# A change to a kernel

A Trainium2 kernel in raw Bass. Each change is traced through the code before it is run; then its result is given, and at the end why.

## The inputs

From the reference program:

~~~python
D_MODEL = 1024
BATCH = 1
SEQ = 256
DEPTH = 2
HEAD_DIM = 64
DIL_PATTERNS = ((128, 1), (512, 4), (2048, 16))
DIL_HEADS = 4
N_DIL_SUB = DIL_HEADS * len(DIL_PATTERNS)
DIL_QKV = N_DIL_SUB * HEAD_DIM
DIL_OUT = DIL_HEADS * HEAD_DIM
DIL_BLOCK = 64
WIN_HALF = 128
WIN_BLOCK = 128
WIN_Q = D_MODEL
WIN_Q_HEADS = WIN_Q // HEAD_DIM
WIN_KV_HEADS = 4
WIN_KV = WIN_KV_HEADS * HEAD_DIM
N_BRANCH = 2
SPLITS = (DIL_QKV, 2 * DIL_QKV, 3 * DIL_QKV,
          3 * DIL_QKV + WIN_Q, 3 * DIL_QKV + WIN_Q + WIN_KV, 3 * DIL_QKV + WIN_Q + 2 * WIN_KV)
IN_COLS = 3 * DIL_QKV + WIN_Q + 2 * WIN_KV + N_BRANCH * D_MODEL
N_EXPERTS = 16
CAPACITY_FACTOR = 2
D_EXPERT = 1024
RMS_EPS = 1e-6
NEG_INF = -1e30
N_MIXERS = 2
EPS = 1e-6
MEM_LEN = 256
MIX_WIDTH = D_MODEL
MEM_HEADS = 4
MEM_HEAD_DIM = 64
MEM_WIDTH = MEM_HEADS * MEM_HEAD_DIM
SEQ_WIDTH = MIX_WIDTH - MEM_WIDTH
A_HEAD_DIM = 64
A_HEADS = SEQ_WIDTH // A_HEAD_DIM
A_KV_RANK = 256
IDX_HEADS = 8
IDX_DIM = 64
Q_BLOCK = 128
def setup_inputs(seed=0):
    out = dict(first_inputs(seed))
    for name, value in second_inputs(seed + 1).items():
        if name != "x":
            out[name + "_2"] = value
    return out
def setup_inputs(seed=0):
    import zlib
    import numpy as np
    out = dict(_drawn_inputs(seed))
    spreads = {}
    factors = {'mem_norm_2': 8.0,
     'ffn_norm_2': 8.0,
     'a_kv_norm_2': 2.77,
     'b_conv_b_2': 9.134,
     'peer_u_2': 2.906,
     'b_d_skip_2': 3.565,
     'b_out_norm_2': 4.943}
    for name, (base, spread) in spreads.items():
        noise = np.random.default_rng([zlib.crc32(name.encode()), seed]).standard_normal(out[name].shape)
        drawn = base * np.exp(spread * noise) if base else spread * noise
        out[name] = __import__('jax').numpy.asarray(drawn.astype(out[name].dtype))
    for name, factor in factors.items():
        out[name] = (out[name] * factor).astype(out[name].dtype)
    return out
~~~

## The kernel

This version passes the check below. Parts that the changes do not touch are left out, as marked.

~~~python
from contextlib import ExitStack
import concourse.bass as bass
from concourse import mybir
F32 = mybir.dt.float32
U32 = mybir.dt.uint32
ALU = mybir.AluOpType
ACT = mybir.ActivationFunctionType
AX_X = mybir.AxisListType.X
P = 128
NEG = -1.0e30
LOW = -3.0e38
PF = {}
# ... lines 13 to 15 left out
    at = 0
# ... lines 17 to 19 left out
        PF[name] = (at, at + n)
        at += n
    PF["all"] = (0, at)
    at = 0
# ... lines 24 to 28 left out
    at = 0
# ... lines 30 to 53 left out
class Lane:
    def __init__(self, e, done, at, in_order):
        self.e, self.done, self.at, self.n, self.in_order, self.met = e, done, at, 0, in_order, {}
    def wait_ge(self, sem, value):
        if value > self.met.get(id(sem), 0):
            self.met[id(sem)] = value
            self.e.wait_ge(sem, value)
    def did(self, inst, *names):
        inst.then_inc(self.done, 1)
        self.n += 1
        for name in names:
            self.at.put(name, self.done, self.n)
        if self.in_order:
            self.wait_ge(self.done, self.n)
    def land(self, inst, sem, count, name=None):
        inst.then_inc(sem, 16)
        count[id(sem)] = count.get(id(sem), 0) + 16
        if name:
            self.at.put(name, sem, count[id(sem)])
# ... lines 73 to 75 left out
    def take(self, name):
        k = self.order.pop(0)
        before, self.held[k] = self.held.get(k), name
        self.order.append(k)
        return k, before
# ... lines 81 to 88 left out
def program(nc, I, out):
    ctx = ExitStack()
    with ctx:
        def sb(name, shape, dt=F32):
# ... lines 93 to 95 left out
        Y = sb("Y", [P, 2, 1024])
        HT = sb("HT", [P, 8, 256])
        wbuf = sb("wbuf", [P, 7, 4096])
        co = sb("co", [P, CO["all"][1]])
        pf = sb("pf", [P, PF["all"][1]])
        X = sb("X", [P, 2, 1024])
# ... lines 102 to 108 left out
        tensor_done, vector_done, scalar_done, pool_done = (sem(n) for n in (
            "tensor_done", "vector_done", "scalar_done", "pool_done"))
        tile_landed = [sem(f"tile_landed{k}") for k in range(7)]
        rows_landed = [sem(f"rows_landed{k}") for k in range(12)]
        near_landed = [sem(f"near_landed{k}") for k in range(2)]
# ... lines 114 to 120 stand in the diff
        place, shape, in_spare = {}, {}, {}
        def C(name):
            return co[:, CO[name][0]:CO[name][1]]
        ident = C("ident")
        def gain(name, c):
            return pf[:, PF[name][0] + c:PF[name][0] + c + 1]
# ... lines 127 to 131 left out
        def small(a, n):
            return sm[:, a:a + n]
        def ps(job):
            return PS[place[job]]
# ... lines 136 to 143 left out
        def drain(steps):
            for _ in steps:
# ... lines 146 to 157 stand in the diff
        GT = arv(7680, 11776, "p (c t) -> p c t", c=16)
        OAT = arv(15622, 16134, "p (c t) -> p c t", c=2)
# ... lines 160 to 164 left out
        HE = HT[:, :, :].rearrange("p c (t e) -> p c e t", e=2)
# ... lines 166 to 169 left out
        def mixer_jobs():
            jobs = []
# ... lines 172 to 185 left out
        def seven(l):
            jobs = [(job, f"w{w}", a) for job, w, kind, a, _ in mixer_jobs()[3:9]]
# ... lines 188 to 276 left out
        PT = arv(2048, 3072, "p (g t) -> p g t", g=4)
        XE = arv(3072, 7168, "p (g c n) -> p g c n", g=4, c=8)
        SI = arv(7168, 9216, "p (k n) -> p k n", k=2)
        AT = arv(9216, 11264, "p (k c n) -> p k c n", k=2, c=8)
        YE = arv(11264, 12288)
# ... lines 282 to 294 left out
        gb = arv(15360, 16384)
# ... lines 296 to 318 left out
        def mem_units(p, l, QM, tiles):
            mx, nm, den = small(208, 8), small(216, 8), small(224, 8)
            us = []
            for hp in range(2):
                for i in range(tiles):
# ... lines 324 to 336 left out
                    last = i == tiles - 1
# ... lines 338 to 429 left out
        def wtile(name):
            k, nk, n = shape[name]
            return wbuf[:, k, 0:nk * n].rearrange("p (k n) -> p k n", k=nk)
        def sync_program(S):
            count, tiles = {}, Ring(7)
            def load_parts(name, src, nk, n):
                k, before = tiles.take(name)
                if before:
                    S.wait_ge(*at[f"{before}.used"])
                shape[name] = (k, nk, n)
                S.land(S.e.dma_start(wbuf[:, k, 0:nk * n], src), tile_landed[k], count, name)
# ... lines 441 to 444 left out
            def table(name, src, n, k, before):
                if before:
                    S.wait_ge(*at[f"{before}.used"])
                S.land(S.e.dma_start(cbuf[:, k, 0:n], src), table_landed[k], count, name)
            def row(name, key):
                a, b = PR[key]
                S.land(S.e.dma_start(gb, I["pr"][0:1, a:b].to_broadcast([P, b - a])), landed["row"], count, name)
            def mixer_tiles(l):
                W = I["w_in"][l]
                def tile_of(j):
                    if j == 0:
                        k, before = tiles.take(f"m{l}.w0")
                        if before:
                            S.wait_ge(*at[f"{before}.used"])
# ... lines 459 to 500 left out
            def expert_tiles(l):
# ... lines 502 to 521 left out
                            else:
                                load_chunk(f"x{l}.{n}{g}.w{c}", W, l, g, c)
# ... lines 524 to 529 stand in the diff
                        S.wait_ge(*at["x1.xe3.1"])
                        S.land(S.e.dma_start(Y[:, :, :], I["mem_2"][0].rearrange("(i p) n -> p i n", p=P)),
                               landed["mem"], count, "mem.in")
                        row("row.final", "final")
                    if l and g > 1:
# ... lines 535 to 541 stand in the diff
            S.land(S.e.dma_start(X[:, 1, :], I["x"][0, 128:256, :]), landed["x1"], count, "x1")
            S.land(S.e.dma_start(pf[:, :], I["pf"]), landed["gains"], count, "gains")
            for l in range(2):
                mixer_tiles(l)
                S.wait_ge(*at[f"m{l}.win.pv7"])
                S.land(S.e.dma_start(ar[:, 13680:13808], I["w_router"][l]), landed["router"], count,
                       f"x{l}.wr")
                if l == 0:
                    S.wait_ge(*at["m0.t11.out"])
# ... lines 551 to 555 left out
            S.wait_ge(*at["x1.tn3.4"])
# ... lines 557 to 573 left out
            S.wait_ge(*at["fin.x1"])
# ... lines 575 to 589 left out
            for hp in range(2, 6):
                S.wait_ge(*at[f"ma1.bm{hp - 2}.used"])
# ... lines 592 to 623 left out
        def tensor_program(T):
            banks = Ring(8)
            def take(job, keep=False):
                k, before = banks.take(job)
                if before:
                    T.wait_ge(*at[f"{before}.out"])
                place[job] = k
                if keep:
                    banks.keep(k)
                return PS[k]
            def release(job):
                banks.release(place[job])
            def mm(o, pairs):
                for n, (l, r) in enumerate(pairs):
                    m = T.e.matmul(o, l, r, start=(n == 0), stop=(n == len(pairs) - 1))
                return m
            def tr(o, i):
                return T.e.transpose(o, i, ident[0:i.shape[0], 0:i.shape[0]])
# ... lines 642 to 686 left out
            def attend(p, units, lag):
                opened = set()
                for k in range(len(units) + lag + 1):
# ... lines 690 to 709 left out
                    if j >= 0 and units[j]["pv"]:
# ... lines 711 to 716 left out
                        for job, po, c0, w, b, i0, v, start, stop, pair in units[j]["pv"]:
# ... lines 718 to 720 left out
                            m = T.e.matmul(ps(job)[po:po + 64, c0:c0 + w], v, block_of(of[pair], b, i0, w),
                                           start=start, stop=stop, tile_position=(0, po))
# ... lines 723 to 725 left out
            def raw(p, i, k, before, src=X):
                T.wait_ge(*at[before])
                b = take(f"{p}.t{i}{k}")
# ... lines 729 to 741 stand in the diff
                T.wait_ge(*at[f"{p}.dg"])
                b = take(f"{p}.rr")
                for i in range(2):
                    m = mm(b[:, 128 * i:128 * i + 128], [(C("ones"), rdiag[:, i, :])])
                T.did(m, f"{p}.rr")
                b = [take(f"{jobs[1]}.{k}") for k in range(2)]
                T.wait_ge(*at[f"{p}.w0b"])
                v = wbuf[:, shape[f"{p}.w0"][0], 2048:4096].rearrange("p (c n) -> p c n", c=8)
                for c in range(8):
                    for k in range(2):
                        m = T.e.matmul(b[k][:, 0:256], v[:, c, 128 * k:128 + 128 * k], rhs[:, c],
                                       start=(c == 0), stop=(c == 7))
                    if c % 2:
                        T.did(m, f"{p}.raw{c // 2}", *([f"{jobs[1]}.0", f"{jobs[1]}.1", *names] if c == 7 else []))
# ... lines 756 to 801 left out
            def project(l, jobs, lag):
                late = None
                for n, (job, w, kind, x, _) in enumerate(jobs):
                    done = [f"m{l}.w{w}.used"] if n + 1 == len(jobs) or jobs[n + 1][1] != w else []
                    if kind in "EM" and job not in ("q0", "q2", "q4"):
# ... lines 807 to 814 left out
                        continue
                    if late:
                        part_two(*late, keep=not lag)
# ... lines 818 to 824 stand in the diff
                    if job == "q4":
                        b = take(f"m{l}.q4")
                        for k in range(2):
                            for c in range(8):
                                if k == 0:
                                    scaled_pair(f"m{l}", c)
                                m = T.e.matmul(b[:, 256 * k:256 * k + 256], v[:, c, 128 * k:128 * k + 128], HE[:, c],
# ... lines 832 to 842 left out
            def gates(l):
                for c in range(16):
                    v = tile(f"m{l}.w{8 + c // 4}")
                    b = take(f"m{l}.g{c}")
                    T.did(mm(b[:, 0:256], [(v[:, d, 128 * (c % 4):128 * (c % 4) + 128], HT[:, d, :]) for d in range(8)]),
                          f"m{l}.g{c}", *([f"m{l}.w{8 + c // 4}.used"] if c % 4 == 3 else []))
# ... lines 849 to 856 stand in the diff
                for c in TS4[:3]:
                    T.wait_ge(*at[f"{p}va{c}.out"])
                side = project(l, jobs[9:], False)
                for _ in attend(f"m{l}.dil", with_bufs(dil_units(l), tb_dil, pb_dil), 2):
# ... lines 861 to 902 left out
            def experts(l, extra):
# ... lines 904 to 953 left out
                def wide(jobs, name, lhs, halves):
                    for job in jobs:
                        take(job)
                    for c in range(8):
# ... lines 958 to 960 left out
                        for n in range(2):
                            for k in range(4):
                                v = expert_rows(f"{name}.w{c}", k)
                                m = T.e.matmul(ps(jobs[n])[32 * k:32 * k + 32, :], lhs(c, k),
                                               v[:, 512 * n:512 * n + 512], start=(c == 0), stop=(c == 7),
                                               tile_position=(0, 32 * k))
# ... lines 967 to 978 left out
                def down(g):
                    wide([f"{p}d{g}.{i}" for i in range(2)], f"{p}d{g}",
                         lambda c, k: AT[:, g % 2, c, 32 * k:32 * k + 32], [f"{p}tn{g}.{c}.out" for c in (0, 4)])
                    for n in range(2):
                        T.wait_ge(*at[f"{p}d{g}.{n}.out"])
                    T.wait_ge(*at[f"{p}pt{g // 2 * 2}.out"])
                    for i in range(2):
                        for n in range(2):
# ... lines 987 to 992 stand in the diff
                    if g == 0:
# ... lines 994 to 996 left out
                    next(extra, None)
# ... lines 998 to 1004 stand in the diff
                job = f"ma.r{half}{i}"
# ... lines 1006 to 1010 left out
                for c in todo:
                    T.wait_ge(*at[f"mm{i}.o.out" if c > 5 else f"ma{i}.os{c // 2}.out"])
# ... lines 1013 to 1015 left out
                if todo and len(given[job]) == 9:
                    T.did(m, job, *([f"ma.wo{half}.used"] if i else []))
                    if given[job][0]:
                        release(job)
            def index_queries():
                v = tile("ma.w2")
# ... lines 1022 to 1029 stand in the diff
                T.wait_ge(*at["ma.dg"])
                b = take("ma.rr")
                T.did(mm(b[:, 0:128], [(C("ones"), rdiag[:, 0, :])]), "ma.rr")
# ... lines 1033 to 1045 left out
            def keys_and_values(i):
# ... lines 1047 to 1051 left out
                proj_N(f"ma{i}.vv1", ukv[:, 2:4], i, 512, 256, *(["ma.ukv.used", "ma1.ct.used"] if i else []), lhs=aCT)
            def index_weights(i):
                T.wait_ge(*at[f"ma{i}.iwt"])
# ... lines 1055 to 1062 stand in the diff
                w3 = tile("ma.w3")
                b = take("ma0.ik")
                for c in range(8):
                    scaled_pair("ma", c)
                    m = T.e.matmul(b[:, 0:128], w3[:, c, 0:128], HT[:, c, 0:128], start=(c == 0), stop=(c == 7))
# ... lines 1068 to 1077 left out
                T.wait_ge(*at["mem.v11.out"])
                T.wait_ge(*at["mem.v10.out"])
# ... lines 1080 to 1085 left out
                w0 = tile("ma.w0")
# ... lines 1087 to 1120 left out
            def first_scores(h):
                T.wait_ge(*at["keys0"])
# ... lines 1123 to 1127 left out
            def prep_first():
                for k in range(2):
                    raw("p0", 0, k, f"ma.r{k}0.out")
                for k in range(2):
                    T.wait_ge(*at[f"p0.t0{k}.out"])
                wq, w0, w1 = tile("p0.wq0"), tile("ma.w0"), tile("ma.w1")
# ... lines 1134 to 1163 left out
            def unit_values(p, u, k):
                T.wait_ge(*at[f"{p}.t{k}.0.out"])
                for job, po, c0, w, b, i0, v, start, stop, _ in u["pv"]:
                    if (po, c0, start) == (0, 0, True):
                        take(job, keep=True)
                    m = T.e.matmul(ps(job)[po:po + 64, c0:c0 + w], v, block_of(u, b, i0, w), start=start, stop=stop,
                                   tile_position=(0, po))
# ... lines 1171 to 1270 left out
                        v = tile(p + "w0")
# ... lines 1272 to 1411 left out
            T.wait_ge(*at["ident"])
# ... lines 1413 to 1421 left out
        def vector_program(V):
            def copy(o, i, *names):
                V.did(V.e.tensor_copy(o, i), *names)
            def tt(o, a, b, op, *names):
                V.did(V.e.tensor_tensor(o, a, b, op), *names)
            def ts(o, i, s1, s2, op0, op1, *names):
                if op1 is None:
                    V.did(V.e.tensor_scalar(o, i, s1, None, op0), *names)
                else:
                    V.did(V.e.tensor_scalar(o, i, s1, s2, op0, op1), *names)
# ... lines 1432 to 1437 left out
            def turned(p, dst):
# ... lines 1439 to 1442 left out
            def mean_a(p, i, n=1024):
                V.wait_ge(*at[f"{p}.ss{i}0"])
                ts(part[:, i:i + 1], sums[:, i, 0:1], 1.0 / n, 1e-6, ALU.mult, ALU.add)
            def mean_b(p, i, n=1024):
                V.wait_ge(*at[f"{p}.ss{i}1"])
                ts(rstd2[:, i:i + 1], sums[:, i, 1:2], 1.0 / n, part[:, i:i + 1], ALU.mult, ALU.add, f"{p}.ms{i}")
            def scaled(p, i, src=X):
                V.wait_ge(*at[f"{p}.r{i}"])
                ts(half_of(Y, i, 0), half_of(src, i, 0), rstd2[:, i:i + 1], None, ALU.mult, None, f"{p}.a{i}")
            def gained_part(p, gname, i, k):
                job, g0 = f"{p}.t{i}{k}", PF[gname][0] + 4 * k
                V.wait_ge(*at[job])
                tt(HT[:, 4 * k:4 * k + 4, 128 * i:128 * i + 128], ps(job)[:, :].rearrange("p (k t) -> p k t", k=4),
                   pf[:, g0:g0 + 4].unsqueeze(2).to_broadcast([P, 4, 128]), ALU.mult, job + ".out")
# ... lines 1457 to 1462 stand in the diff
                V.wait_ge(*at[f"{p}.r0"])
                ts(Y[:, 0, :], src[:, 0, :], rstd2[:, 0:1], None, ALU.mult, None, f"{p}.a0", f"{p}.b0")
                mean_a(p, 1)
                mean_b(p, 1)
                scaled(p, 1, src)
                gained(p, gname)
            def root_rows(p):
                for i in range(2):
                    V.wait_ge(*at[f"{p}.r{i}"])
                    ts(rdiag[:, i, :], ident, rstd2[:, i:i + 1], None, ALU.mult, None, *([f"{p}.dg"] if i else []))
            def scale_turned(p):
                for n in range(4):
                    V.wait_ge(*at[f"{p}.raw{n}"])
                    h = HT[:, 2 * n:2 * n + 2, :]
# ... lines 1477 to 1487 stand in the diff
                copy(rrow_eo.rearrange("p (e t) -> p e t", e=2), ps(p + ".rr")[:, 0:256].rearrange("p (t e) -> p e t", e=2),
                     p + ".rr.out")
                V.wait_ge(*at[p + ".q0"])
                stt(QK[:, 0:2, :], two(ps(p + ".q0")[:, :]), 1.0, rrow_eo.unsqueeze(1).to_broadcast([P, 2, 256]),
                    ALU.mult, ALU.mult, p + ".q0.out")
                scale_turned(p)
                for k in range(2):
                    V.wait_ge(*at[f"{p}.q2.{k}"])
                    stt(QK[:, 2 + k, :], ps(f"{p}.q2.{k}")[:, 0:256], 1.0, rrow_eo, ALU.mult, ALU.mult,
                        f"{p}.q2.{k}.out", *([p + ".q2.out"] if k else []))
                if shape[p + ".sum1"][1]:
                    V.wait_ge(*at[shape[p + ".sum1"][1] + ".used"])
                token_sums(l, token_quarters("q6"), p + ".ts")
            def square(p, i, h):
                x = half_of(X, i, h)
                V.did(V.e.tensor_tensor_reduce(arv(15104, 15616), x, x, 1.0, 0.0, ALU.mult, ALU.add, sums[:, i, h:h + 1]),
                      f"{p}.ss{i}{h}")
# ... lines 1505 to 1626 left out
            def mixer(l):
                p = f"m{l}."
                jobs = mixer_jobs()
                drain(projected(l, jobs[:9], True))
                V.wait_ge(*at["rows"])
                V.wait_ge(*at["consts"])
# ... lines 1633 to 1684 left out
            def memory():
                yield
                V.wait_ge(*at["mem.in"])
                norm("mem", "mem", Y)
                yield
                for l in range(2):
                    V.wait_ge(*at[f"mem.v{l}0"])
                    copy(VM[l][:, 0, :], ps(f"mem.v{l}0")[:, 0:256], f"mem.v{l}0.out")
                    yield
            def experts(l, extra):
                p = f"x{l}."
                m1, s1 = small(16, 2), small(18, 2)
# ... lines 1697 to 1728 left out
                def pick(g, k):
                    job, g0 = f"{p}xe{g}.{k}", PF[f"norm_ffn{l}"][0] + 4 * k
# ... lines 1731 to 1735 left out
                V.wait_ge(*at[f"{p}g0.w5.used"])
# ... lines 1737 to 1746 left out
                def down(g):
                    V.wait_ge(*at[f"{p}d{g}"])
                    copy(YE[:, 0:512], ps(f"{p}d{g}.0")[:, :], f"{p}d{g}.0.out")
# ... lines 1750 to 1759 stand in the diff
                        for m in range(2, 4):
                            pick(m, 0)
                            pick(m, 1)
                        V.wait_ge(*at[p + "pt2"])
                        copy(PT[:, 2:4, :], two(ps(p + "pt2")[:, :]), p + "pt2.out")
                    next(extra, None)
                    if g:
                        down(g - 1)
                    V.wait_ge(*at[f"{p}tn{g}.4"])
# ... lines 1769 to 1790 stand in the diff
                for i in range(2):
                    V.wait_ge(*at[f"fin.r{i}"])
                    stt(X[:, i, :], X[:, i, :], small(14 + i, 1), gb, ALU.mult, ALU.mult, f"fin.x{i}")
# ... lines 1794 to 1803 left out
            def latent_mean(i):
                V.wait_ge(*at[f"mc{i}.ss"])
# ... lines 1806 to 1814 left out
            def mix_a():
                V.wait_ge(*at["ma.rr"])
                copy(rrow[:, 0:128], ps("ma.rr")[:, 0:128], "ma.rr.out")
                for n in range(4):
                    V.wait_ge(*at[f"ma.raw{n}"])
# ... lines 1820 to 1857 left out
            def prep_first():
# ... lines 1859 to 1865 left out
                V.wait_ge(*at["row.ffn20"])
# ... lines 1867 to 1933 left out
            def other_half():
                memory = with_bufs(mem_units("mm1", 0, half(aQM, 1), 1), tb_a[1], pb_a[1])
                heads = with_bufs(a_units(1), tb_a[1], pb_a[1])
                for n in range(64):
# ... lines 1938 to 1957 left out
                    if n == 44:
                        V.wait_ge(*at["row.ffn20b"])
# ... lines 1960 to 2138 left out
            def prep_tile(i):
                p = f"p1{i}"
                for n in range(38, 64):
# ... lines 2142 to 2145 left out
                    if n == 43:
                        V.wait_ge(*at["row.ffn21"])
# ... lines 2148 to 2175 left out
            def final_last():
                Yh, m = [half_of(Y, 1, h) for h in range(2)], small(426, 1)
                collect(1, 1)
                V.wait_ge(*at["row.final2"])
# ... lines 2180 to 2187 left out
            def final_tile(i):
# ... lines 2189 to 2194 left out
                V.wait_ge(*at["row.final2"])
# ... lines 2196 to 2200 left out
            V.wait_ge(*at["x0"])
# ... lines 2202 to 2215 left out
        def scalar_program(A):
            count = {}
            def copy(o, i, *names):
                A.did(A.e.copy(o, i), *names)
            def act(o, i, f, *names, **kw):
                A.did(A.e.activation(o, i, f, **kw), *names)
            def square(p, i, h, src=X):
                act(junk, half_of(src, i, h), ACT.Square, f"{p}.ss{i}{h}", accum_out=sums[:, i, h:h + 1])
# ... lines 2224 to 2226 left out
            def turned(p, dst):
# ... lines 2228 to 2231 left out
            def gained_part(p, gname, i, k):
                job = f"{p}.t{i}{k}"
                A.wait_ge(*at[job])
                for n in range(4):
                    act(HT[:, 4 * k + n, 128 * i:128 * i + 128], ps(job)[:, 128 * n:128 * n + 128], ACT.Copy,
                        *([job + ".out"] if n == 3 else []), scale=gain(gname, 4 * k + n))
# ... lines 2238 to 2267 left out
            def attend(p, units, lag, nt, after=None):
                for k in range(len(units) + lag + 1):
                    yield
                    if k < len(units):
# ... lines 2272 to 2275 left out
                        for gi, g in enumerate(u["soft"]):
                            a0, n = g["cols"]
                            bi, c0, _, tab, _ = g["parts"][0]
# ... lines 2279 to 2282 left out
                            else:
                                act(u["tb"][:, a0:a0 + n], u["tb"][:, a0:a0 + n], ACT.Exp, *names,
                                    bias=g["nm"], scale=u.get("scale", 1.0), accum_out=g["den"])
# ... lines 2286 to 2317 left out
                    ending(l, late)
# ... lines 2319 to 2329 stand in the diff
                for n, _ in enumerate(attend(f"m{l}.dil", with_bufs(dil_units(l), tb_dil, pb_dil), 2, 3)):
                    if n == 0:
                        side = projected(l, jobs[9:])
# ... lines 2333 to 2362 left out
            def memory():
# ... lines 2364 to 2366 left out
                for l in range(2):
                    A.wait_ge(*at[f"mem.k{l}"])
                    copy(KM[l], two(ps(f"mem.k{l}")[:, :]), f"mem.k{l}.out")
                    A.wait_ge(*at[f"mem.v{l}1"])
                    copy(VM[l][:, 1, :], ps(f"mem.v{l}1")[:, 0:256], f"mem.v{l}1.out")
                    yield
            def experts(l, extra):
                p = f"x{l}."
                norm_ffn(f"x{l}", lambda i, h: f"m{l}.r{h}{i}.out")
                m1, s1 = small(16, 2), small(18, 2)
                A.wait_ge(*at[p + "nm1"])
                for i in range(2):
                    act(af[:, i, :], ps(p + "rt")[:, 16 * i:16 * i + 16], ACT.Exp, *([p + "ex"] if i else []),
                        bias=m1[:, i:i + 1], scale=rstd2[:, i:i + 1], accum_out=s1[:, i:i + 1])
# ... lines 2381 to 2390 left out
                        act(SI[:, g % 2, 512 * n:512 * n + 512], ps(f"{p}g{g}.{n}")[:, :], ACT.Silu, f"{p}g{g}.{n}.out")
# ... lines 2392 to 2397 stand in the diff
                        for k in range(2):
                            pick(1, k)
                        A.wait_ge(*at[p + "pt0"])
                        copy(PT[:, 0:2, :], two(ps(p + "pt0")[:, :]), p + "pt0.out")
                    next(extra, None)
                    if g:
# ... lines 2404 to 2419 stand in the diff
                if scale == 1.0:
# ... lines 2421 to 2423 left out
            def latent_square(i, junk):
# ... lines 2425 to 2520 left out
            def unit_exp(p, u, k):
                A.wait_ge(*at[f"{p}.nm{k}"])
                for n, g in enumerate(u["soft"]):
                    a0, w = g["cols"]
                    bi, c0, _, tab, _ = g["parts"][0]
                    v = u["tb"][:, a0:a0 + w]
                    act(v, ps(f"{p}.s{k}.{bi}")[:, c0:c0 + w] if tab is None else v, ACT.Exp,
                        *([f"{p}.s{k}.{bi}.out"] if tab is None else []), *([f"{p}.e{k}"] if n else []),
                        bias=g["nm"], accum_out=g["den"])
# ... lines 2530 to 2578 left out
            def root_row(p):
                A.wait_ge(*at[f"{p}.ms"])
                act(small(425, 1), small(424, 1), ACT.Sqrt, f"{p}.sr")
            def mix_b(i):
                p, k0 = f"b{i}.", PF["conv"][0]
                memory = with_bufs(mem_units(f"b{i}m", 1, bQM, 1), tb_b, pb_b[i])
                def raw(c, m):
                    A.wait_ge(*at[f"{p}x{c}"])
                    A.wait_ge(*at[p + "xr"])
                    x = ps(f"{p}x{c}")
                    copy(bXR[:, c:c + m, 3:131], x[:, 0:128 * m].rearrange("p (k t) -> p k t", k=m))
                    for k in range(m):
                        w = pf[:, k0 + 30 + c + k:k0 + 31 + c + k]
                        act(bXC[:, c + k, :], x[:, 128 * k:128 * k + 128], ACT.Identity, *([f"{p}x{c}.out"] if k + 1 == m else []),
                            scale=w, bias=gain("convb", c + k))
# ... lines 2594 to 2596 left out
                for n in range(38):
# ... lines 2598 to 2630 left out
                    if 18 <= n < 24:
# ... lines 2632 to 2641 left out
                        for k in range(2):
                            h = 2 * hp + k
                            act(bEE[hp % 3][:, k, 128:256], bTM[:, hp % 2, k, :], ACT.Exp, *([f"{p}ex{hp}"] if k else []),
                                bias=b_nac[:, h:h + 1])
                    if n == 28:
                        A.wait_ge(*at[p + "tr"])
# ... lines 2648 to 2652 left out
            def route(l, i, q):
# ... lines 2654 to 2658 left out
                if before:
                    A.wait_ge(*at[before + ".ss"])
# ... lines 2661 to 2738 left out
                yield from prep_tile(i)
# ... lines 2740 to 2746 stand in the diff
            stage(0, 1, None, beside(0), 1)
# ... lines 2748 to 2750 left out
        def pool_program(G):
            count, rows = {}, Ring(12)
# ... lines 2753 to 2757 left out
            def weight_sums(l):
                jobs = seven(l)
                for n, (job, w, a) in enumerate(jobs):
                    p = f"m{l}.{job}"
                    held = shape[f"m{l}.sum{n // 2}"][1] if n < 3 else None
                    if held:
                        G.wait_ge(*at[held + ".used"])
                    if n > 2:
                        G.wait_ge(*at[f"m{l}.{jobs[n - 3][0]}.ps"])
# ... lines 2767 to 2777 left out
            def gather(l, i):
                for j in range(128):
# ... lines 2780 to 2789 left out
                    G.wait_ge(*at[f"{before}.used"])
# ... lines 2791 to 2799 left out
            G.wait_ge(*at["ident"])
# ... lines 2801 to 2826 left out
        at.counting = False
        block = ctx.enter_context(nc.Block())
        @block.sync
        def _(e):
            sync_program(Lane(e, None, at, False))
        @block.gpsimd
        def _(e):
            pool_program(Lane(e, pool_done, at, True))
        @block.scalar
        def _(e):
            scalar_program(Lane(e, scalar_done, at, True))
        @block.vector
        def _(e):
            vector_program(Lane(e, vector_done, at, True))
        @block.tensor
        def _(e):
# ... lines 2843 to 2886 left out
def _arrays(inputs):
# ... lines 2888 to 2892 left out
    def tiles(w, *widths):
        parts, c0 = [], 0
# ... lines 2895 to 2917 left out
    a["peer_w_q_2"] = all_tiles(g["peer_w_q_2"], 512, 512, 512, 512)
# ... lines 2919 to 2924 stand in the diff
          col(g["mix_norm_2"][0]), col(g["mix_norm_2"][1]), col(g["ffn_norm_2"][0]), col(g["ffn_norm_2"][1]),
          col(g["mem_norm_2"]), col(g["b_gate"][0]), col(g["b_gate"][1])]
    pf += [col(g["b_conv_w_2"][0, k]) for k in range(4)]
    pf += [col(g["b_conv_b_2"][0]), col(g["a_kv_norm_2"][0]), col(g["b_out_norm_2"][0])]
    a["pf"] = np.ascontiguousarray(np.concatenate(pf, axis=1))
# ... lines 2930 to 2938 left out
def kernel(**inputs):
# ... lines 2940 to 2943 left out
    arrays, I = {}, {}
    for name, v in _arrays(inputs).items():
        arrays[f"in_{name}"] = v
        I[name] = nc.dram_tensor(f"in_{name}", v.shape, mybir.dt.from_np(v.dtype), kind="ExternalInput").ap()
# ... lines 2948 to 2951 left out
~~~

## The check

Each version is built for the chip and then run in the instruction-level simulator with its race detector on. The run must end, and the outputs must be finite and agree with the reference within bounds. A version can fail by a data race, a semaphore race, a deadlock, NaN or inf, wrong values, a read of memory that it has not written, or a refusal by the build. The simulator fills memory that was never written with NaN and refuses most reads of bytes that still belong to an earlier tile. The race detector takes semaphore waits and drains, with what follows from them, as order. Queue order serves between TensorE's matmuls and transposes, except in the row-tile case below; on another engine it does not order a compute instruction's write after an earlier compute instruction's read, whatever the distance. It also counts as data races, when nothing orders them, two engines on one PSUM bank and 32-partition quadrant, reads included; two matmuls from different row tiles of one tiling mode into one bank and quadrant; and two Pool instructions in which different Q7 cores both read or both write the same 16 partitions, the cores being counted from each operand's start partition. A wait on an engine's compute instruction covers its earlier compute instructions. Most reads of SBUF or PSUM bytes last written under another tensor's name are refused, padding included.

## Change 1, to the kernel above

~~~diff
--- before.py
+++ after.py
@@ -114,7 +114,7 @@
         table_landed = [sem(f"table_landed{k}") for k in range(2)]
         spare_landed = [sem(f"spare_landed{k}") for k in range(4)]
         landed = {n: sem(f"{n}_landed") for n in (
-            "ident", "gains", "consts", "half", "x0", "x1", "rows", "router", "relin", "mem", "bias", "keys0", "keys1", "row")}
+            "ident", "gains", "consts", "half", "x0", "x1", "rows", "router", "relin", "mem", "piece", "bias", "keys0", "keys1", "row")}
         zd_written = sem("zd_written")
         out_written = sem("out_written")
         at = Marks()
@@ -146,12 +146,18 @@
                 pass
         TS4 = (0, 2, 4, 6)
         HALVES = [(i, h) for i in range(2) for h in range(2)]
+        LAST = [(0, 512, 0), (512, 256, 4), (768, 256, 6)]
         rdiag, rrow, rrow_eo = Y[:, 0, 0:256].rearrange("p (i t) -> p i t", i=2), Y[:, 0, 256:512], Y[:, 0, 512:768]
         sums = small(0, 4).rearrange("p (i h) -> p i h", i=2)
         part, rstd2 = small(4, 2), small(8, 2)
+        sums3 = [[small(2 * i + n, 1) if n < 2 else small(432 + i, 1) for n in range(3)] for i in range(2)]
+        sums3y = [[small(428 + 2 * i + n, 1) if n < 2 else small(434 + i, 1) for n in range(3)] for i in range(2)]
         junk = arv(14592, 15104)
         def half_of(v, i, h):
             return v[:, i, 512 * h:512 * h + 512]
+        def part_of(v, i, n):
+            c0, w, _ = LAST[n]
+            return v[:, i, c0:c0 + w]
         QK = arv(0, 5632, "p (c t) -> p c t", c=22)
         VA = arv(5632, 7168, "p (i n) -> p i n", i=2)
         VW = arv(7168, 7680, "p (i n) -> p i n", i=2)
@@ -524,6 +530,18 @@
                 def down(g):
                     for c in range(8):
                         load_chunk(f"x{l}.d{g}.w{c}", "w_expert_down", l, g, c)
+                def last_down():
+                    for _, w, t0 in LAST:
+                        for t in range(t0, t0 + w // 128):
+                            name, src = f"x{l}.d3.w{t}", I["w_expert_down"][l, 3, t]
+                            if t < 7:
+                                load_parts(name, src, 4096 // w, w)
+                                continue
+                            k, before = tiles.take(name)
+                            S.wait_ge(*at[f"{before}.used"])
+                            shape[name] = (k, 4096 // w, w)
+                            S.land(S.e.dma_start(wbuf[:, k, 0:2048], src[:, 0:2048]), landed["piece"], count, name)
+                            S.land(S.e.dma_start(wbuf[:, k, 2048:4096], src[:, 2048:4096]), tile_landed[k], count, name + "b")
                 for g in range(4):
                     gate_up(g)
                     if g == 1 and l:
@@ -535,7 +553,7 @@
                         load(f"mem.w{g - 2}", I["w_mem_kv_2"][g - 2], 0, 8, 512)
                     if g:
                         down(g - 1)
-                down(3)
+                last_down()
             first = CO["nhalf"][1]
             S.land(S.e.dma_start(X[:, 0, :], I["x"][0, 0:128, :]), landed["x0"], count, "x0")
             S.land(S.e.dma_start(co[:, 0:first], I["co"][:, 0:first]), landed["ident"], count, "ident")
@@ -729,13 +747,20 @@
                 for n in range(4):
                     m = tr(b[:, 128 * n:128 * n + 128], src[:, i, 512 * k + 128 * n:512 * k + 128 * n + 128])
                 T.did(m, f"{p}.t{i}{k}")
-            def two_unscaled(p, jobs, v, rhs, *names):
+            def raw_part(p, i, n, before, src):
+                c0, w, _ = LAST[n]
+                T.wait_ge(*at[before])
+                b = take(f"{p}.t{i}{n}")
+                for a in range(0, w, 128):
+                    m = tr(b[:, a:a + 128], src[:, i, c0 + a:c0 + a + 128])
+                T.did(m, f"{p}.t{i}{n}")
+            def two_unscaled(p, jobs, v, rhs, turned, *names):
                 b = take(jobs[0])
                 for k in range(2):
                     for c in range(8):
-                        if k == 0 and c % 4 == 0:
+                        if k == 0 and c in turned:
                             for i in range(2):
-                                T.wait_ge(*at[f"{p}.t{i}{c // 4}.out"])
+                                T.wait_ge(*at[f"{p}.t{i}{turned.index(c)}.out"])
                         m = T.e.matmul(b[:, 256 * k:256 * k + 256], v[:, c, 128 * k:128 * k + 128], rhs[:, c],
                                        start=(c == 0), stop=(c == 7))
                 T.did(m, jobs[0])
@@ -818,7 +843,8 @@
                         late = None
                     v = tile(f"m{l}.w{w}")
                     if job == "q0":
-                        two_unscaled(f"m{l}", (f"m{l}.q0", f"m{l}.q2"), v, HE, f"m{l}.w0.used")
+                        two_unscaled(f"m{l}", (f"m{l}.q0", f"m{l}.q2"), v, HE,
+                                     (0, 4, 6) if l else (0, 4), f"m{l}.w0.used")
                     if job in ("q0", "q2"):
                         yield
                         continue
@@ -849,8 +875,9 @@
                     yield
             def mixer(l):
                 p = f"m{l}."
-                for i, k in HALVES:
-                    raw(f"m{l}", i, k, f"x0.y3.{i}{k}.out" if l else f"x{i}")
+                if l == 0:
+                    for i, k in HALVES:
+                        raw("m0", i, k, f"x{i}")
                 jobs = mixer_jobs()
                 drain(project(l, jobs[:9], True))
                 T.wait_ge(*at["consts"])
@@ -987,6 +1014,39 @@
                             b = take(f"{p}y{g}.{i}{n}")
                             T.did(mm(b[:, :], [(PT[:, g, 128 * i:128 * i + 128], YE[:, 512 * n:512 * n + 512])]),
                                   f"{p}y{g}.{i}{n}")
+                def turn_part(n):
+                    if l:
+                        raw_part("ma", 0, n, f"fin.y0{n}", Y)
+                        return
+                    for i in range(2):
+                        raw_part("m1", i, n, f"x0.y3.{i}{n}.out", X)
+                def last_down():
+                    for n, (c0, w, t0) in enumerate(LAST):
+                        per = 1024 // w
+                        b = take(f"{p}d3.{n}")
+                        for c in range(8):
+                            name, x = f"{p}d3.w{t0 + c // per}", c % per
+                            if n and c == 4:
+                                turn_part(n - 1)
+                            if n == 0 and c % 4 == 0:
+                                T.wait_ge(*at[f"{p}tn3.{c}.out"])
+                            if x == 0:
+                                T.wait_ge(*at[name])
+                            if (n, c) == (2, 6):
+                                T.wait_ge(*at[name + "b"])
+                            v = wtile(name)
+                            for k in range(4):
+                                m = T.e.matmul(b[32 * k:32 * k + 32, 0:w], AT[:, 1, c, 32 * k:32 * k + 32], v[:, 4 * x + k, :],
+                                               start=(c == 0), stop=(c == 7), tile_position=(0, 32 * k))
+                            if x + 1 == per:
+                                T.did(m, f"{name}.used", *([f"{p}d3.{n}"] if c == 7 else []))
+                        T.wait_ge(*at[f"{p}d3.{n}.out"])
+                        T.wait_ge(*at[f"{p}d3.{n}.out2"])
+                        T.wait_ge(*at[f"{p}pt2.out"])
+                        for i in range(2):
+                            b = take(f"{p}y3.{i}{n}")
+                            T.did(mm(b[:, 0:w], [(PT[:, 3, 128 * i:128 * i + 128], YE[:, c0:c0 + w])]), f"{p}y3.{i}{n}")
+                    turn_part(2)
                 pick(0)
                 for g in range(4):
                     gate_up(g)
@@ -998,7 +1058,7 @@
                     if g:
                         down(g - 1)
                     turn(g)
-                down(3)
+                last_down()
                 drain(extra)
             given = {}
             def out_product(half, i, chunks, keep=False):
@@ -1022,8 +1082,8 @@
                 b = take("ma0.iq0")
                 for k in range(2):
                     for c in range(8):
-                        if k == 0 and c % 4 == 0:
-                            T.wait_ge(*at[f"ma.t0{c // 4}.out"])
+                        if k == 0 and c in (0, 4, 6):
+                            T.wait_ge(*at[f"ma.t0{(0, 4, 6).index(c)}.out"])
                         m = T.e.matmul(b[:, 128 * k:128 * k + 128], v[:, c, 128 * k:128 * k + 128], HT[:, c, 0:128],
                                        start=(c == 0), stop=(c == 7))
                 T.did(m, "ma0.iq0")
@@ -1055,8 +1115,6 @@
                 b = take(f"ma{i}.iw")
                 T.did(T.e.transpose(b[:, 0:64], aIWT[64:128, 128 * i:128 * i + 128], ident[64:128, 64:128]), f"ma{i}.iw")
             def mix_a():
-                for k in range(2):
-                    raw("ma", 0, k, f"fin.y0{k}", Y)
                 index_queries()
                 for k in range(2):
                     raw("ma", 1, k, f"ma.y1{k}", Y)
@@ -1457,6 +1515,13 @@
             def gained(p, gname):
                 for i, k in ((0, 0), (1, 0), (1, 1)):
                     gained_part(p, gname, i, k)
+            def gained_last(p, gname, i, n):
+                c0, w, _ = LAST[n]
+                job, a, m = f"{p}.t{i}{n}", c0 // 128, w // 128
+                g0 = PF[gname][0] + a
+                V.wait_ge(*at[job])
+                tt(HT[:, a:a + m, 128 * i:128 * i + 128], ps(job)[:, 0:w].rearrange("p (k t) -> p k t", k=m),
+                   pf[:, g0:g0 + m].unsqueeze(2).to_broadcast([P, m, 128]), ALU.mult, job + ".out")
             def norm(p, gname, src=X):
                 mean_a(p, 0)
                 mean_b(p, 0)
@@ -1477,11 +1542,16 @@
                     tt(h, h, rrow.unsqueeze(1).to_broadcast([P, 2, 256]), ALU.mult, f"{p}.ht{n}")
             def first_mixer_norm(l):
                 p = f"m{l}"
-                V.wait_ge(*at["gains"])
-                gained(p, f"norm_mix{l}")
-                for i in range(2):
-                    mean_a(p, i)
-                    mean_b(p, i)
+                if l:
+                    for i in range(2):
+                        V.wait_ge(*at[f"m1.ss{i}2"])
+                        ts(rstd2[:, i:i + 1], sums3[i][2], 1.0 / 1024, part[:, i:i + 1], ALU.mult, ALU.add, f"m1.ms{i}")
+                else:
+                    V.wait_ge(*at["gains"])
+                    gained(p, f"norm_mix{l}")
+                    for i in range(2):
+                        mean_a(p, i)
+                        mean_b(p, i)
                 root_rows(p)
                 V.wait_ge(*at[p + ".rr"])
                 copy(rrow, ps(p + ".rr")[:, 0:256])
@@ -1750,10 +1820,40 @@
                     for i, n in HALVES:
                         V.wait_ge(*at[f"{p}y{g}.{i}{n}"])
                         x = half_of(X, i, n)
-                        tt(x, x, ps(f"{p}y{g}.{i}{n}")[:, :], ALU.add, f"{p}y{g}.{i}{n}.out",
-                           *([p + "end"] if (g, i, n) == (3, 1, 1) else []))
-                        if g == 3 and l:
-                            tt(half_of(Y, i, n), x, gb[:, 512 * n:512 * n + 512], ALU.mult, f"fin.y{i}{n}")
+                        tt(x, x, ps(f"{p}y{g}.{i}{n}")[:, :], ALU.add, f"{p}y{g}.{i}{n}.out")
+                wms, ms1 = small(10, 2), small(12, 2)
+                def part_means(n):
+                    for i in range(2):
+                        m = (ms1 if l else part)[:, i:i + 1]
+                        V.wait_ge(*at[f"fin.x.ss{i}{n}" if l else f"m1.ss{i}{n}"])
+                        ts(m, sums3[i][n], 1.0 / 1024, m if n else 1e-6, ALU.mult, ALU.add)
+                        if l:
+                            w = wms[:, i:i + 1]
+                            V.wait_ge(*at[f"fin.ss{i}{n}"])
+                            ts(w, sums3y[i][n], 1.0 / 1024, w if n else 0.0, ALU.mult, ALU.add)
+                def summed(i, n):
+                    V.wait_ge(*at[f"{p}y3.{i}{n}"])
+                    x = part_of(X, i, n)
+                    tt(x, x, ps(f"{p}y3.{i}{n}")[:, 0:LAST[n][1]], ALU.add, f"{p}y3.{i}{n}.out")
+                def weighted(i, n):
+                    c0, w, _ = LAST[n]
+                    tt(part_of(Y, i, n), part_of(X, i, n), gb[:, c0:c0 + w], ALU.mult, f"fin.y{i}{n}")
+                def last_down():
+                    for n, (c0, w, _) in enumerate(LAST):
+                        V.wait_ge(*at[f"{p}d3.{n}"])
+                        copy(YE[:, c0:c0 + w // 2], ps(f"{p}d3.{n}")[:, 0:w // 2], f"{p}d3.{n}.out")
+                        summed(0, n)
+                        if l:
+                            weighted(0, n)
+                            summed(1, n)
+                            gained_last("ma", "mix20", 0, n)
+                            weighted(1, n)
+                        else:
+                            summed(1, n)
+                            for i in range(2):
+                                gained_last("m1", "norm_mix1", i, n)
+                        if n < 2:
+                            part_means(n)
                 for g in range(4):
                     gate_up(g)
                     if g == 0:
@@ -1769,22 +1869,19 @@
                     copy(AT[:, g % 2, 4:8, :], ps(f"{p}tn{g}.4")[:, :].rearrange("p (k n) -> p k n", k=4), f"{p}tn{g}.4.out")
                 if l:
                     V.wait_ge(*at["row.final"])
-                down(3)
+                last_down()
                 if l:
                     return
                 drain(extra)
                 first_mixer_norm(1)
             def row_norms():
                 wms, ms1 = small(10, 2), small(12, 2)
-                gained_part("ma", "mix20", 0, 0)
                 for i in range(2):
                     m, w = ms1[:, i:i + 1], wms[:, i:i + 1]
-                    V.wait_ge(*at[f"fin.x.ss{i}1"])
-                    ts(m, sums[:, i, 0:1], 1.0 / 1024, 1e-6, ALU.mult, ALU.add)
-                    ts(w, small(2 * i + 428, 1), 1.0 / 1024, None, ALU.mult, None)
-                    ts(m, sums[:, i, 1:2], 1.0 / 1024, m, ALU.mult, ALU.add, f"fin.ms{i}")
-                    V.wait_ge(*at[f"fin.ss{i}"])
-                    ts(w, small(2 * i + 429, 1), 1.0 / 1024, w, ALU.mult, ALU.add)
+                    V.wait_ge(*at[f"fin.x.ss{i}2"])
+                    ts(m, sums3[i][2], 1.0 / 1024, m, ALU.mult, ALU.add, f"fin.ms{i}")
+                    V.wait_ge(*at[f"fin.ss{i}2"])
+                    ts(w, sums3y[i][2], 1.0 / 1024, w, ALU.mult, ALU.add)
                     ts(rstd2[:, i:i + 1], m, 1e-6, w, ALU.mult, ALU.add, f"ma.ms{i}")
                 V.wait_ge(*at["ma.r0"])
                 ts(rdiag[:, 0, :], ident, rstd2[:, 0:1], None, ALU.mult, None, "ma.dg")
@@ -2319,11 +2416,11 @@
             def mixer(l):
                 p = f"m{l}."
                 A.wait_ge(*at["gains"])
-                for i, h in HALVES if l else HALVES[2:]:
-                    if (i, h) == (1, 0):
-                        gained_part(f"m{l}", f"norm_mix{l}", 0, 1)
-                    A.wait_ge(*at[f"x0.y3.{i}{h}.out" if l else "x1"])
-                    square(f"m{l}", i, h)
+                if l == 0:
+                    gained_part("m0", "norm_mix0", 0, 1)
+                    A.wait_ge(*at["x1"])
+                    for h in range(2):
+                        square("m0", 1, h)
                 jobs = mixer_jobs()
                 drain(projected(l, jobs[:9]))
                 side = iter(())
@@ -2392,6 +2489,17 @@
                 def down(g):
                     A.wait_ge(*at[f"{p}d{g}"])
                     copy(YE[:, 512:1024], ps(f"{p}d{g}.1")[:, :], f"{p}d{g}.1.out")
+                def last_down():
+                    for n, (c0, w, _) in enumerate(LAST):
+                        A.wait_ge(*at[f"{p}d3.{n}"])
+                        copy(YE[:, c0 + w // 2:c0 + w], ps(f"{p}d3.{n}")[:, w // 2:w], f"{p}d3.{n}.out2")
+                        for i in range(2):
+                            A.wait_ge(*at[f"{p}y3.{i}{n}.out"])
+                            act(junk[:, 0:w], part_of(X, i, n), ACT.Square, f"fin.x.ss{i}{n}" if l else f"m1.ss{i}{n}",
+                                accum_out=sums3[i][n])
+                            if l:
+                                A.wait_ge(*at[f"fin.y{i}{n}"])
+                                act(junk[:, 0:w], part_of(Y, i, n), ACT.Square, f"fin.ss{i}{n}", accum_out=sums3y[i][n])
                 for g in range(4):
                     gate_up(g)
                     if g == 0:
@@ -2404,16 +2512,8 @@
                         down(g - 1)
                     A.wait_ge(*at[f"{p}tn{g}.0"])
                     copy(AT[:, g % 2, 0:4, :], ps(f"{p}tn{g}.0")[:, :].rearrange("p (k n) -> p k n", k=4), f"{p}tn{g}.0.out")
-                down(3)
+                last_down()
                 drain(extra)
-            def row_sums():
-                for i, h in HALVES:
-                    if (i, h) == (1, 0):
-                        gained_part("ma", "mix20", 0, 1)
-                    A.wait_ge(*at[f"x1.y3.{i}{h}.out"])
-                    square("fin.x", i, h)
-                    A.wait_ge(*at[f"fin.y{i}{h}"])
-                    act(junk, half_of(Y, i, h), ACT.Square, *([f"fin.ss{i}"] if h else []), accum_out=small(428 + 2 * i + h, 1))
             def own(job, dst, scale=1.0):
                 A.wait_ge(*at[job])
                 src = ps(job)[:, 0:128 * dst.shape[1]].rearrange("p (k t) -> p k t", k=dst.shape[1])
@@ -2740,7 +2840,6 @@
             for l in range(2):
                 mixer(l)
                 experts(l, memory() if l else rel_tables())
-            row_sums()
             mix_a()
             prep_first()
             stage(0, 0, 1, other_half(), 1)
@@ -2919,6 +3018,11 @@
     for n in ("w_expert_gate", "w_expert_up", "w_expert_down"):
         e = g[n].reshape(2, 4, 4, 8, 128, 1024).transpose(0, 1, 3, 4, 2, 5)
         a[n] = np.ascontiguousarray(e.reshape(2, 4, 8, 128, 4096))
+    last = g["w_expert_down"].reshape(2, 4, 4, 8, 128, 1024)[:, 3].transpose(0, 2, 3, 1, 4)
+    for c0, w, t0 in ((0, 512, 0), (512, 256, 4), (768, 256, 6)):
+        n, per = w // 128, 1024 // w
+        v = last[..., c0:c0 + w].reshape(2, n, per, 128, 4, w).transpose(0, 1, 3, 2, 4, 5)
+        a["w_expert_down"][:, 3, t0:t0 + n] = v.reshape(2, n, 128, 4096)
     def col(v):
         return v.reshape(-1, 128).T
     pf = [col(g["norm_mix"][0]), col(g["norm_mix"][1]), col(g["norm_ffn"][0]), col(g["norm_ffn"][1]),
~~~

### Trace

1. Hunks in order.
- `landed["piece"]`: new semaphore.
- `LAST`, `sums3` (sm 0-3, 432-433), `sums3y` (428-431, 434-435), `part_of`.
- Sync `last_down`: eight wbuf tiles, t=7 as two DMAs; replaces `down(3)`.
- Tensor `raw_part`, `two_unscaled(turned)`; `raw` of m1 removed from `mixer`.
- Tensor `turn_part`, `last_down`: banks `d3.n`, `y3.in`, `m1.tin`, `ma.t0n`.
- `index_queries` waits on three parts; `raw("ma",0,…)` removed.
- Vector `gained_last`, `first_mixer_norm`, `down` (drops `p+"end"`), `part_means`, `last_down`, `row_norms`.
- Scalar `mixer`, `last_down` (YE copy, squares); `row_sums` removed.
- Host relayout of `w_expert_down[:, 3]`.

2. Layout. `last` is [l, c, p, k, n]. For w=512: n=4, per=2, so tile t holds (x, k, w) and row `4*x+k` of `wtile` (nk=8). For w=256: per=4, nk=16, tiles 4,5 and 6,7. `name + "b"` is awaited at (2,6): tile 6+6//4=7, x=2, rows 8-11, columns 2048-3071, the second DMA. c=4,5 read columns 0-2047, covered by the wait at `x == 0` on `piece`. Values and shapes agree.

3. DMA semaphores. `piece` gets 16 per layer; the l=1 transfer comes after `S.wait_ge(*at[f"m{l}.win.pv7"])` with l=1, long after the tensor wait for 16. Only the second half raises `tile_landed[k]`, so each semaphore has one transfer in flight. `w7.used` is put at c=7, after both halves are read.

4. PSUM bank of `d3.n`. Both evacuating engines wait on the same mark:
- Vector: `V.wait_ge(*at[f"{p}d3.{n}"])`, then `copy(YE[:, c0:c0 + w // 2], ps(f"{p}d3.{n}")[:, 0:w // 2], ...out)`.
- Scalar: `A.wait_ge(*at[f"{p}d3.{n}"])`, then `copy(YE[:, c0 + w // 2:c0 + w], ps(f"{p}d3.{n}")[:, w // 2:w], ...out2)`.
`ps(job)` is `PS[place[job]]`, one of the ring of 8, and `take(f"{p}d3.{n}")` gives one bank per n. For l=0, n=0, Vector reads columns 0-255 and Scalar columns 256-511 of that bank, all 128 partitions, so all four quadrants. The earlier `down` kept them apart through `d{g}.0` and `d{g}.1`, two banks.

5. Does any chain order the two copies? The scalar lane before its copy, n=0: `copy(AT[:, g % 2, 0:4, :], …tn3.0)`, then only the wait on `d3.0`. It never waits on `d3.0.out`. The vector lane before its copy: the `AT` copy `tn3.4.out`, for l=1 `row.final`, then the wait on `d3.0`. It never waits on `.out2`. The mark `d3.0` is a tensor increment, which precedes both copies and so carries neither. Only TensorE joins them afterwards, with `T.wait_ge(...out)` and `T.wait_ge(...out2)`. For n=1 the scalar lane has waited on `y3.10.out`, which covers Vector's n=0 copy but not its n=1 copy; n=2 is alike with columns 0-127 against 128-255. The Trainium skill, PSUM — Partial Sum Buffer, states that a ScalarE read with a VectorE read on one bank and quadrant collides, at disjoint columns too. The check counts this as a data race, reads included. It arises at l=0, n=0.

6. Deadlock, l=0. Tensor n=0 finishes `d3.0`, waits for both copies, issues `y3.00`, `y3.10`. Vector: copy, `summed(0,0)`, `summed(1,0)`, then waits `m1.t00`. Tensor n=1 at c=4 runs `turn_part(0)`, which waits `x0.y3.00.out`, already supplied; Vector then does `gained_last`, and `part_means(0)` waits `m1.ss00`, which Scalar issues after `y3.00.out`. Vector then waits `d3.1`. No cycle. The takes run d3.0, y3.00, y3.10, d3.1, t00, t10, y3.01, y3.11, d3.2 (bank of d3.0, `.out` done), t01 (y3.00), t11 (y3.10), y3.02 (d3.1), y3.12 (t00), t02 (t10), t12 (y3.01); every `.out` precedes in the vector order. The reuse of a `d3.n` bank waits only on `.out` in `take`, but `.out2` was awaited directly after the matmuls.

7. Deadlock, l=1. Vector: `summed(0,n)`, `weighted(0,n)` puts `fin.y0n`, `summed(1,n)`, `gained_last` waits `ma.t0n`, which needs only `fin.y0n`. Scalar waits `fin.y1n`, put after `gained_last`; its copy of `d3.{n+1}` follows. Tensor reaches `turn_part(n)` at c=4 before it waits on `d3.{n+1}.out2`, so the chain unwinds.

8. HT overwritten earlier. `gained_last` writes HT after `m1.t00` or `ma.t00`, tensor marks later than every earlier tensor read of HT; a wait covers earlier instructions of that engine. Readers of HT on other engines in the expert phase are in lines left out, as is the memory norm's last use of HT and Y, paced by `next(extra, None)`.

9. `Y[:, 0, …]` as `rdiag`. `ma.dg` is written after `row_norms` waits `fin.ss02` and after `gained_last` waited `ma.t02`, so the square and transposes of Y are done. The removed `row_sums` waits reappear per part in scalar `last_down`.

10. Sums. `part_means(0)` starts from 1e-6 (or 0.0), n=1 adds, and `first_mixer_norm` or `row_norms` adds part 2 after `…ss{i}2`. Each read has its wait. Scalar writes sm 0-3 after `y3.in.out`, later on Vector than its earlier reads. The width of `sm` and other users of columns 432-435 are left out. `m1.t00.out`, `t01`, `t02` cover chunks 0-3, 4-5, 6-7, matching `turned` (0, 4, 6).

11. The mark `p + "end"` is no longer put; no printed line waits on it, and any user is left out. YE rewrite at n=0 follows `d3.0`, after the `y2` matmuls that read YE in tensor order.

12. Weighing. Layout, semaphores, waits and sums close. The fault in steps 4 and 5 holds on every schedule, since no wait links the two PSUM reads, and is first met at `x0.d3.0`. The forecast is a data race by PSUM bank conflict between the vector and scalar copies.

Verdict before the run: it fails with a data race (chance of passing: 4 in 100).

### Result

The version failed with a data race.

~~~text
PsumBankConflict: PSUM bank conflict (core 0): Activation READ(ps7) and the earlier DVE READ(ps7) both use PSUM bank 7, partitions 0-31, and nothing orders them: the earlier instruction is DVE instruction #397 and engine Activation is only synchronized with DVE instructions through #396.
Prior Instruction I-9421 : DVE TensorCopy wait:S[tensor_done]>=290 out=[dt.float32@ar_set+11264:[[16384, 128], [1, 256]]] in=[dt.float32@ps7_set:[[512, 128], [1, 256]]]  update:S[vector_done]++1
Current Instruction I-3358 : ACT TensorCopy wait:S[tensor_done]>=290 out=[dt.float32@ar_set+11520:[[16384, 128], [1, 256]]] in=[dt.float32@ps7_set+256:[[512, 128], [1, 256]]]  update:S[scalar_done]++1
~~~

## Trying a fix

Steps 4 and 5 found this fault. DVE TensorCopy I-9421 reads `ps7` columns 0-255 into `YE`, and ACT TensorCopy I-3358 reads columns 256-511. Both wait only for `tensor_done` 290, and Activation is ordered only through DVE #396, not #397. The second read needs a wait on the first one's `.out`.

~~~diff
--- before.py
+++ after.py
@@ -2493,4 +2493,5 @@
                     for n, (c0, w, _) in enumerate(LAST):
                         A.wait_ge(*at[f"{p}d3.{n}"])
+                        A.wait_ge(*at[f"{p}d3.{n}.out"])
                         copy(YE[:, c0 + w // 2:c0 + w], ps(f"{p}d3.{n}")[:, w // 2:w], f"{p}d3.{n}.out2")
                         for i in range(2):
~~~

The added wait orders the two reads in all three parts of both layers. It closes no cycle: Vector's copy of part n needs `d3.n` and the squares of part n-1, which Scalar issues earlier, and the `y3` products and transposes (`m1.t0` and `m1.t1` at l=0, `ma.t0` at l=1) of the part before, which TensorE issues before `d3.n`. The `y3` and transpose banks have one printed reader each. What remains is left-out code: the width of `sm` at columns 432-435, users of `junk`, and a later race that this stop hid. Chance of passing: 77 in 100.

The patched version passed the check.

The run confirms that the added wait cures the conflict and that no second fault appears in the check; the patched version was not run on a chip. The patch keeps both engines at the evacuation but gives up the overlap of their two copies. One engine for the whole bank, or a bank for each half, would also do, so "The second read needs a wait" names one cure of several. The older `d3.n` wait before the new one is now redundant.

## Why change 1 failed

The rule is the check's: two engines on one PSUM bank and quadrant race unless something orders them, reads included. Before the change, separate banks protected these lines: the copies in `down` read `d{g}.0` and `d{g}.1`.

A chip could go wrong too if the two reads overlap in time (not run): the Trainium skill, PSUM — Partial Sum Buffer, reports error status 1004 and wrong read data for such a pair.

The trace in hindsight. Steps 4 and 5 decided it, and they hold.

Steps 8, 10 and 11 rested on left-out lines: other readers of HT and Y, the width of `sm` and the users of columns 432-435, and any user of `p + "end"`. The patched version keeps those parts and passes the check, which settles them for the check only. The message does not name the layer, so `x0.d3.0` in step 12 stays likely.

To carry over. When a change splits the evacuation of one PSUM job by columns between VectorE and ScalarE, check whether both halves lie in one bank and quadrant. A wait on the same matmul mark does not order the two reads; they need separate banks or quadrants, one engine, or waits that put one read after the other.
